# A change to a kernel

A Trainium2 kernel in raw Bass. Each change is traced through the code before it is run; then its result is given, and at the end why.

## The inputs

From the reference program:

~~~python
D_MODEL = 1024
BATCH = 1
SEQ = 256
DEPTH = 1
HEAD_DIM = 64
GRID_W = 64
NA_HEADS = 8
NA_KH_MAX = 8
NA_KW = 16
NA_QCB = NA_KW
NA_SPAN = 2 * NA_KW
SW_HEADS = 8
SW_KV_HEADS = 2
SW_WINDOW = 128
SW_BLOCK = 128
T5_BUCKETS = 32
T5_MAX_DIST = 128
FFN_HIDDEN = -(-8 * D_MODEL // (3 * 256)) * 256
A_W = NA_HEADS * HEAD_DIM
B_QW = SW_HEADS * HEAD_DIM
B_KVW = SW_KV_HEADS * HEAD_DIM
IN_WIDTHS = [A_W, A_W, A_W, B_QW, B_KVW, B_KVW, D_MODEL, D_MODEL]
IN_WIDTH = sum(IN_WIDTHS)
IN_SPLITS = list(np.cumsum(IN_WIDTHS)[:-1])
RMS_EPS = 1e-6
NEG_INF = -1e30
CHUNK = 64
MIX_WIDTH = D_MODEL
RET_WIDTH = MIX_WIDTH // 2
RWKV_WIDTH = MIX_WIDTH - RET_WIDTH
RET_HEADS = 4
RET_HEAD_DIM = RET_WIDTH // RET_HEADS
RWKV_HEAD_DIM = 64
RWKV_HEADS = RWKV_WIDTH // RWKV_HEAD_DIM
DECAY_LORA = 64
AAA_LORA = 64
GATE_LORA = 128
RWKV_COLS = 3 * RWKV_WIDTH + DECAY_LORA + AAA_LORA + GATE_LORA
IN_COLS = 4 * RET_WIDTH + RWKV_COLS
N_GROUPS = 4
EXPERTS_PER_GROUP = 8
TOP_K = 2
def setup_inputs(seed=0):
    out = dict(first_inputs(seed))
    for name, value in second_inputs(seed + 1).items():
        if name != "x":
            out[name + "_2"] = value
    return out
def setup_inputs(seed=0):
    import zlib
    import numpy as np
    out = dict(_drawn_inputs(seed))
    spreads = {}
    factors = {'q_norm_a': 3.502,
     'k_norm_a': 3.23,
     'q_norm_b': 4.144,
     'k_norm_b': 4.974,
     'sink_b': 6.514,
     't5_table': 3.097,
     'ret_gn_gain_2': 3.738,
     'rwkv_k_k_2': 3.939,
     'rwkv_gn_gain_2': 7.001,
     'norm2_gain_2': 2.877,
     'b_route_group_2': 8.0,
     'b_route_expert_2': 3.577,
     'final_norm_gain_2': 2.852}
    for name, (base, spread) in spreads.items():
        noise = np.random.default_rng([zlib.crc32(name.encode()), seed]).standard_normal(out[name].shape)
        drawn = base * np.exp(spread * noise) if base else spread * noise
        out[name] = __import__('jax').numpy.asarray(drawn.astype(out[name].dtype))
    for name, factor in factors.items():
        out[name] = (out[name] * factor).astype(out[name].dtype)
    return out
~~~

## The kernel

This version passes the check below. Parts that the changes do not touch are left out, as marked.

~~~python
from contextlib import ExitStack
import numpy as np
import concourse.bass as bass
from concourse import mybir
F32 = mybir.dt.float32
F32R = mybir.dt.float32r
I32 = mybir.dt.int32
ALU = mybir.AluOpType
ACT = mybir.ActivationFunctionType
AX = mybir.AxisListType.X
P = 128
T = 256
# ... lines 13 to 27 left out
RET_H, RET_D = 4, 128
# ... lines 29 to 33 left out
E = 32
EG = 4
CAP = 32
NG = E // EG
# ... lines 38 to 79 left out
def constants():
# ... lines 81 to 106 left out
    half = RET_D // 2
    inv = np.float32(10000.0) ** (-np.arange(half, dtype=np.float32) / np.float32(half))
# ... lines 109 to 120 left out
def t5_one_hot():
    rel = np.arange(-(T - 1), T + 1)
    half, exact = 16, 8
    n = np.abs(rel)
    large = exact + (np.log(np.maximum(n, 1) / exact) / np.log(128 / exact) * (half - exact)).astype(np.int32)
    bucket = (rel > 0) * half + np.where(n < exact, n, np.minimum(large, half - 1))
# ... lines 127 to 130 left out
def plan_fills():
# ... lines 132 to 181 left out
    for u in range(FFK // 2):
        for name in ("gate", "up"):
            if u == 0 and name == "up":
# ... lines 185 to 278 left out
def build(nc, A, out):
# ... lines 280 to 289 left out
    with ExitStack() as ctx:
        def sb(name, shape, dt=F32):
            return ctx.enter_context(nc.sbuf_tensor(name, shape, dt))
        def sem(name):
            return ctx.enter_context(nc.semaphore(name))
# ... lines 295 to 308 left out
        lora, gup, sig_g = (cst[:, slice(*HELD[n])] for n in ("lora", "gup", "gate"))
        tanh_w = cst[0:64, slice(*HELD["tanh"])]
# ... lines 311 to 319 left out
        def area(lay, name, *shape, of=None):
# ... lines 321 to 324 left out
            elif len(shape) == 3:
                v = v.rearrange("p (a b c) -> p a b c", a=shape[0], b=shape[1])
            elif len(shape) == 4:
# ... lines 328 to 391 left out
        quad = [piece(QUAD * n, EG, 4 * 512) for n in range(NQ)]
        quad = [[q[:, j] for j in range(EG)] for q in quad]
# ... lines 394 to 399 left out
        G, Gw = (area(LE, n, NT, EG, CAP, of=spent) for n in ("G", "Gw"))
# ... lines 401 to 407 left out
        GT_last = [GT_pair[j // 2].rearrange("p (j t q) -> p j t q", j=2, t=NT)[:, j % 2] for j in range(EG)]
# ... lines 409 to 418 left out
        def slot_of(place, j):
            lo = 2 * QUAD * place + SLOT * j
            return arena[:, lo:lo + SLOT]
# ... lines 422 to 435 left out
        lg, one1, one2 = (rt[:, lo:lo + 80].rearrange("p (t g e) -> p t g e", t=NT, g=5) for lo in (192, 272, 352))
# ... lines 437 to 439 left out
        e2, gp, w1, w2 = (rt[:, 598 + 2 * n:600 + 2 * n] for n in range(4))
# ... lines 441 to 479 left out
        eps_ready = sem("eps_ready")
        xn_ready = sem("xn_ready")
        diag_ready = sem("diag_ready")
        cross_copied = sem("cross_copied")
        gate_scaled = sem("gate_scaled")
        silu_done = sem("silu_done")
        h_scaled = sem("h_scaled")
        qk_ready = sem("qk_ready")
        max_ready = sem("max_ready")
        exp_ready = sem("exp_ready")
        gates_ready = sem("gates_ready")
        y_ready = sem("y_ready")
        lerp_ready = sem("lerp_ready")
        lora_act = sem("lora_act")
        keys_mixed = sem("keys_mixed")
        key_gate = sem("key_gate")
        sel_ready = sem("sel_ready")
        kk2_ready = sem("kk2_ready")
        kn_ready = sem("kn_ready")
        kn_first = sem("kn_first")
        scan_ready = sem("scan_ready")
        decay_ready = sem("decay_ready")
        rot_ready = sem("rot_ready")
        rw_ready = sem("rw_ready")
        x0_ready = sem("x0_ready")
        mixed_ready = sem("mixed_ready")
        group_ready = sem("group_ready")
        e2_ready = sem("e2_ready")
        route_ready = sem("route_ready")
        share_ready = sem("share_ready")
        share_step = sem("share_step")
        comb_ready = sem("comb_ready")
        count_ready = sem("count_ready")
        quad_in = [[sem(f"quad_in{n}_{k}") for k in range(4)] for n in range(NQ + 1)]
        quad_in.append([sem("x_place_in")])
        quad_in.append({j: sem(f"split_place_in{j}") for j in SPLIT})
        pieces_read = sem("pieces_read")
        onehot_ready = sem("onehot_ready")
        shares_ready = sem("shares_ready")
        at_copied = sem("at_copied")
        u_first = sem("u_first")
        y_first = sem("y_first")
        centre_ready = sem("centre_ready")
        merge_ready = sem("merge_ready")
        oh1_ready = sem("oh1_ready")
        gathered = sem("gathered")
        xg_ready = sem("xg_ready")
        silu_ready = sem("silu_ready")
        h_ready = sem("h_ready")
        gt_filled = sem("gt_filled")
# ... lines 530 to 535 stand in the diff
        out_ready_act = sem("out_ready_act")
        hT_filled = sem("hT_filled")
        hT_ready = sem("hT_ready")
        d0_ready = sem("d0_ready")
        d1_ready = sem("d1_ready")
        scattered = sem("scattered")
        shifted = sem("shifted")
        factor_ready = sem("factor_ready")
        out_ready = sem("out_ready")
        out_done = sem("out_done")
        rpb = A["rpb"]
        RPB = rpb.shape[1]
        rpb_copies = nc.dram_tensor("rpb_copies", (8, GRID_W, RPB), F32, kind="Internal").ap()
        t5_copies = nc.dram_tensor("t5_copies", (8, P, REL), F32, kind="Internal").ap()
        def kxn(w, lo, n):
            return w[:, lo:lo + n].rearrange("(k p) n -> p k n", p=P)
        units, uname = [], {}
        def unit(name, *parts):
            uname[name] = len(units)
            units.append(parts)
        w_in, w_in2 = A["w_in"], A["w_in_2"]
        for u in range(9):
            lo = 512 * u if u < 4 else (2048 if u == 4 else NQKV + 512 * (u - 5))
            n = 256 if u == 4 else 512
            unit(("p1", u), (0, DK, n, kxn(w_in, lo, n)))
        unit(("br", 0), (0, 4, D, kxn(A["w_branch_a"], 0, D)))
        unit(("br", 1), (0, 4, D, kxn(A["w_branch_b"], 0, D)))
        for n in range(2):
            unit(("wo", n), (0, DK, 512, kxn(A["w_out"], 512 * n, 512)))
        for u in range(FFK // 2):
            unit(("ffn", u), (0, DK, 256, kxn(A["w_gate"], 256 * u, 256)),
                 (2048, DK, 256, kxn(A["w_up"], 256 * u, 256)))
        for u in range(-(-FFK // 4)):
            kn = min(4, FFK - 4 * u)
            unit(("down", u), (0, kn, D, A["w_down"][512 * u:512 * u + kn * P, :].rearrange("(k p) n -> p k n", p=P)))
        unit(("rw", 3), (0, DK, 256, kxn(w_in2, 2048 + 1536, 256)))
        for u in (1, 0, 2):
            unit(("rw", u), (0, DK, 512, kxn(w_in2, 2048 + 512 * u, 512)))
        for u in range(4):
            unit(("p2", u), (0, DK, 512, kxn(w_in2, 512 * u, 512)))
        unit(("wo2", 0), (0, DK, 512, kxn(A["w_out_2"], 0, 512)))
        unit(("wo2", 1), (0, DK, 256, kxn(A["w_out_2"], 512, 256)), (2048, DK, 256, kxn(A["w_out_2"], 768, 256)))
        loads_so_far, unit_level = [0] * NSLOT, []
        for n, parts in enumerate(units):
            loads_so_far[n % NSLOT] += 16 * len(parts)
            unit_level.append(loads_so_far[n % NSLOT])
        last_fill = {}
        for u in range(9):
            last_fill[("p1", u)] = ("p1", u, 0 if u == 4 else 1)
        for br in range(2):
# ... lines 586 to 589 left out
        for u in range(FFK // 2):
            last_fill[("ffn", u)] = ("up", u, 1)
# ... lines 592 to 610 left out
        def halves(name, hi):
            for c in range(2):
                chunk(name, c, lambda of, c=c: wview(name, 0, of)[:, 4 * c:4 * c + 4, :], hi[c],
                      (*name, 1) if c else ("half", len(halved)))
# ... lines 615 to 631 left out
        for n in range(FFK):
            u, c = n // 2, n % 2
            chunk(("ffn", u), c, lambda of, u=u, c=c: wview(("ffn", u), c, of), ring[n % 4], (("gate", "up")[c], u, 1))
# ... lines 635 to 650 left out
        before, taken = [], {}
# ... lines 652 to 666 left out
            at_ = hi[at_ // (CHUNK // 2)] - hi[0] + at_ % (CHUNK // 2)
            return hi_r[hi][:, at_:at_ + n]
        def lo_cols(g, k, lo, n):
            return chunks[g][1](ring_r)[:, k, lo:lo + n]
        def wait_chunk_read(eng, g):
            if chunk_last[g] and chunk_last[g][0] == "half":
                eng.wait_ge(half_read, chunk_last[g][1] + 1)
            elif chunk_last[g]:
                wait_filled(eng, *chunk_last[g])
            else:
                name, c = next(key for key, n in chunk_of.items() if n == g)
                eng.wait_ge(down_read, 2 * name[1] + c + 1)
        def wait_split(eng, g):
            eng.wait_ge(lo_ready, g + 1)
        def wait_filled(eng, *key):
            eng.wait_ge(filled, index[key] + 1)
        def wait_emptied(eng, *key):
            eng.wait_ge(emptied[who_of[key]], turn[key] + 1)
        def bank(*key):
            return psum[:, index[key] % 8, :]
        def bank_pair(*key):
            n = index[(*key, 0)] % 8
            assert index[(*key, 1)] % 8 == n + 1
            return psum[:, n:n + 2, :].rearrange("p f (s t) -> p f s t", s=2)
        class Steps:
            def __init__(self, eng, s):
                self.eng, self.sem, self.n, self.drains = eng, s, 0, 0
            def link(self, ins):
                ins.then_inc(self.sem, 1)
                self.n += 1
                self.eng.wait_ge(self.sem, self.n)
            def empty_pair(self, who, ins, *key):
                for n in range(2):
                    assert who_of[(*key, n)] == who and turn[(*key, n)] == self.drains
                    self.drains += 1
                ins.then_inc(emptied[who], 2)
                self.eng.wait_ge(emptied[who], self.drains)
            def empty(self, who, ins, *key):
                assert who_of[key] == who and turn[key] == self.drains, (key, turn[key], self.drains)
                self.drains += 1
                ins.then_inc(emptied[who], 1)
                self.eng.wait_ge(emptied[who], self.drains)
        PARAMS_IN = 16
        ROWS_IN = 16 * 2
        LATER_IN = 16 * 5
        block = ctx.enter_context(nc.Block())
        moe_w = {"gate": A["w_gate_2"], "up": A["w_up_2"], "down": A["w_down_2"]}
        QUADS_PER_GROUP = 6
        ALLQ = NG * QUADS_PER_GROUP
        SPACED = ((2, 0), (2, 1), (2, 2), (NQ, 0), (NQ, 1), (3, 3), (3, 2))
        SETS = 2 * 3
        LAST = NG // 2 - 1
        ROUND_IN = 16 * (NG // 2) * SETS // 2
        RING_END = [[16 * (NG * 3 // 2 - 2)] * EG, [16 * (NG * 3 // 2 - 1)] * (EG - 1) + [16 * (NG * 3 // 2 - 2)]]
        def first_parts(at, i):
            if at == NQ + 2:
                return SPLIT[i]
            return [quad[at][i][:, 512 * n:512 * n + 512] for n in range(4)] if (at, i) in SPACED else [quad[at][i]]
        def ring_level(r, pair, s, j):
            place = s % 2
            in_pair = pair * (16 * SETS // 2)
            if isinstance(r, int):
                return in_pair + 16 * ((s - 1) // 2 if place else (s - 2) // 2)
            return r * ROUND_IN + in_pair + (RING_END[place][j] - ROUND_IN + 16 * (s // 2 + 1))
        GATHERS = ((6, (0, 1)), (5, (2, 3)), (7, (4, 5, 6, 7)))
        GATHERED_AT = ((0, 0), (0, 2), (1, 0))
        def bc(ap, n):
            return ap.unsqueeze(len(ap.shape)).to_broadcast([*ap.shape, n])
        @block.sync
        def _(sp):
            for t in range(NT):
                nc.sync.dma_start(x[:, t, :], A["x"][t * P:(t + 1) * P, :]).then_inc(x_in[t], 16)
            for n, parts in enumerate(units):
                if n >= NSLOT:
                    old = names[n - NSLOT]
                    if old in last_fill:
                        wait_filled(sp, *last_fill[old])
                    else:
                        sp.wait_ge(down_read, 2 * old[1] + 2)
                if n == 0:
                    off, k, w, src = parts[0]
                    for ks, landed in ((slice(0, 2), first_in[0]), (slice(2, 4), first_in[1]), (slice(4, 8), slot_in[0])):
                        nc.sync.dma_start(piece(off, k, w)[:, ks, :], src[:, ks, :]).then_inc(landed, 16)
                    continue
                for off, k, w, src in parts:
                    nc.sync.dma_start(piece((n % NSLOT) * SLOT + off, k, w), src).then_inc(slot_in[n % NSLOT], 16)
            def load_set(r, pair, s, read, js=range(EG)):
                gp, kind = s // 3, ("gate", "up", "down")[s % 3]
                e0 = pair * (2 * EG) + gp * EG
                w = moe_w[kind][e0:e0 + EG] if isinstance(e0, int) else moe_w[kind][bass.ds(e0, EG)]
                w = w.rearrange("j (p k) n -> p j (k n)", p=P)
                for j in js:
                    if read is not None:
                        sp.wait_ge(pieces_read, read[j] if isinstance(read, dict) else read + (j + 1))
                    nc.sync.dma_start(slot_of(s % 2, j), w[:, j, :]).then_inc(ring_in[s % 2][j], 16)
            def half_of(q, e):
                w = moe_w[("gate", "up", "down")[q // 2]][e].rearrange("(p k) n -> p (k n)", p=P)
                return w[:, 2048 * (q % 2):2048 * (q % 2) + 2048]
            def first_load(at, j, *steps, lo=0, hi=4):
                w, col = half_of(*held_in[at, j]), 0
                for n, part in enumerate(first_parts(at, j)):
                    if lo <= n < hi:
                        if steps:
                            wait_filled(sp, *steps[n])
                        nc.sync.dma_start(part, w[:, col:col + part.shape[1]]).then_inc(quad_in[at][j], 16)
                    col += part.shape[1]
            def moe_stream(r, first):
                if first:
                    inv = lambda *names: [("inv", *name) for name in names]
                    wait_filled(sp, "ro", NT - 1)
                    first_load(2, 0, ("natl", "K", 1), ("natl", "V", 1), ("vraw", 1), *inv(("P2", 1)))
                    first_load(2, 1, *inv(("P2T", 1), ("X1", 1), ("P4", 1), ("P4T", 1)))
                    wait_emptied(sp, "mat", "Aak", 1)
                    first_load(NQ, 0, *inv(("T16T", 0), ("Z1", 0), ("Z1", 1), ("X4", 1)))
                    first_load(3, 3, ("mat", "Arb", 1), *inv(("Z2", 0), ("Z2", 1)), ("mT", 0, 0))
                    sp.wait_ge(mixed_ready, 1)
                    first_load(2, 2, ("Q", 0), ("Q", 1), ("gn", 0), ("gn", 1))
                    first_load(NQ, 1, *inv(("TT", 0), ("TT", 1)), ("WT", 0), ("WT", 1))
                    first_load(3, 2, ("mat", "Ark", 1), ("St", 1), ("U", 2, 1), ("mT", 1, 0))
                    sp.wait_ge(mixed_ready, NT)
                    wait_filled(sp, "U", NCH - 1, 1)
                    first_load(2, 3)
                    wait_filled(sp, "Y", 1, 1)
                    first_load(3, 0)
                    first_load(3, 1)
                    sp.wait_ge(mixed_ready, 2 * NT)
                    first_load(NQ, 2)
                    first_load(1, 2)
                    first_load(NQ + 2, 3, hi=2)
                    wait_filled(sp, "wo2", 0, 1)
                    first_load(1, 0)
                    first_load(1, 1)
                    first_load(0, 3)
                    wait_filled(sp, "wo2", 1, 0)
                    first_load(1, 3)
                    first_load(0, 0)
                    wait_filled(sp, "wo2", 1, 1)
                    first_load(NQ + 2, 2)
                    first_load(NQ + 2, 3, lo=2)
                    first_load(0, 1)
                    first_load(0, 2)
                    wait_filled(sp, "logit", NT - 1)
                    first_load(NQ, 3)
                    sp.wait_ge(xn_ready, 2 * NT)
                    sp.wait_ge(scattered, 2 * NT)
                    first_load(NQ + 1, 0)
                    load_set(0, 0, 3, {2: 4}, (2,))
                    load_set(0, 0, 3, {0: 5}, (0,))
                    sp.wait_ge(pieces_read, 8 + 3)
                    nc.sync.dma_start(quad[EXTRA_AT[0]][EXTRA_AT[1]], half_of(*EXTRA)).then_inc(extra_in, 16)
                    load_set(0, 0, 3, {1: 6}, (1,))
                    load_set(0, 0, 4, {0: 13, 2: 16}, (0, 2))
                    load_set(0, 0, 3, {3: 22}, (3,))
                    load_set(0, 0, 4, {3: 14, 1: 20}, (3, 1))
                    load_set(0, 0, 5, 8 * 3 + 4)
# ... lines 822 to 829 stand in the diff
                    sp.wait_ge(pieces_read, LAST * 48 + 8 * (s - 2) + 4 + EG)
                    for n, (lo, hi) in enumerate(((0, 2048), (2048, 3072), (3072, 4096))):
                        nc.sync.dma_start(slot_of(s % 2, EG - 1)[:, lo:hi], w[:, lo:hi]).then_inc(last_in[n], 16)
                else:
                    sp.wait_ge(pieces_read, r * (4 * ALLQ))
                    for s in range(SETS):
                        load_set(r, 0, s, r * (4 * ALLQ) + 8 * (s - 2) + 4 if s > 1 else None)
                    with sp.Fori(1, NG // 2) as pair:
                        for s in range(SETS):
                            load_set(r, pair, s, r * (4 * ALLQ) + pair * 48 + 8 * (s - 2) + 4)
            moe_stream(0, True)
            sp.wait_ge(count_ready, 1)
            most = sp.value_load(cnt[0:1, 0:1], min_val=0, max_val=T)
            with sp.If(most > CAP):
                with sp.Fori(1, ROUNDS) as r:
                    with sp.If(most > r * CAP):
                        moe_stream(r, False)
            for part, (t, n) in enumerate(((0, 1), (0, 0), (1, 0))):
                sp.wait_ge(out_ready, part + 1)
                cols_ = slice(512 * n, 512 * n + 512)
                nc.sync.dma_start(out[t * P:(t + 1) * P, cols_], xn[:, t, cols_]).then_inc(out_done, 16)
            sp.wait_ge(out_done, 16 * 2 * NT)
        @block.gpsimd
        def _(pool):
            pool.wait_ge(rpb_copied, 16)
            for h in range(8):
                for half in range(2):
                    src = bass.AP(tensor=rpb_copies.tensor, offset=h * GRID_W * RPB + (5 - half) * 31 + 15,
                                  ap=[[RPB - 1, GRID_W], [31, 6], [1, GRID_W]])
                    nc.gpsimd.dma_start(biasA[64 * half:64 * half + 64, h], src).then_inc(biasA_in, 16)
            pool.wait_ge(t5_stored, 16)
            src = bass.AP(tensor=t5_copies.tensor, offset=P - 1, ap=[[REL - 1, P], [P * REL, 8], [1, EXT]])
            nc.gpsimd.dma_start(biasB, src).then_inc(biasB_in, 16)
            lo = COLS["norm3"][0]
            for a in range(8):
                nc.gpsimd.dma_start(gain3[16 * a:16 * a + 16, :],
                                    A["cols"][:, lo + a:lo + a + 1].rearrange("(b k) a -> b (k a)", k=DK),
                                    allow_slow_non_contiguous=True).then_inc(gain3_in, 16)
            steps = [0]
            def link(ins):
                ins.then_inc(share_step, 1)
                steps[0] += 1
                pool.wait_ge(share_step, steps[0])
            ptt = nc.gpsimd.tensor_tensor
            pool.wait_ge(share_ready, 1)
            link(ptt(w2, w1, e2, ALU.mult))
            pool.wait_ge(route_ready, 1)
            link(ptt(oh1, oh1, bc(w1, E), ALU.mult))
            link(ptt(oh2, oh2, bc(w2, E), ALU.mult))
            ptt(comb, oh1, oh2, ALU.add).then_inc(comb_ready, 1)
            pool.wait_ge(pieces_read, 8)
            nc.gpsimd.dma_start(final_gain, A["final_gain"].to_broadcast([P, D])).then_inc(gain_in, 16)
        @block.tensor
        def _(pe):
# ... lines 884 to 894 left out
            def mm_halves(o, lhs, rhs, start, stop):
                for r in (slice(0, 64), slice(64, 128)):
# ... lines 897 to 1113 left out
            for u in range(5):
# ... lines 1115 to 1118 left out
                elif u:
# ... lines 1120 to 1130 left out
            def scores(i):
# ... lines 1132 to 1135 left out
                for pair in range(2):
                    for par in range(2):
                        rows_ = slice(64 * par, 64 * par + 64)
# ... lines 1139 to 1216 left out
            for u in range(FFK // 2):
                for c, name in enumerate(("gate", "up")):
# ... lines 1219 to 1246 left out
            for c in RW_ORDER:
# ... lines 1248 to 1261 left out
                if c == 4:
                    banks = [begin("kn", h).rearrange("p (f t) -> p f t", f=2) for h in range(2)]
                    pe.wait_ge(kn_ready, 1)
                    for f in range(2):
                        if f:
                            pe.wait_ge(kn_first, 2)
                        for h in range(2):
                            r = slice(32 * (2 * h + f), 32 * (2 * h + f) + 32)
# ... lines 1270 to 1315 left out
            def head_rows(par):
                return slice(64 * par, 64 * par + 64)
            def tokens(t, c):
                return slice(P * t + CH * c, P * t + CH * c + CH)
# ... lines 1320 to 1353 left out
            for name, _ in INVERSE:
                lhs, rhs, needs = steps[name]
                for t in range(NT):
                    b = begin("inv", name, t).rearrange("p (i q) -> p i q", i=8)
                    for need in needs:
                        if need == "mat A":
                            wait_emptied(pe, "mat", "A", 1)
                        elif need == "merge16":
                            pe.wait_ge(merge_ready, 1)
                        elif need == "merge32":
                            pe.wait_ge(merge_ready, 2)
                        elif need == "X0":
# ... lines 1366 to 1392 left out
            def state_add(b, c, side, right):
                t, r = c // 2, slice(64 * (c % 2), 64 * (c % 2) + 64)
# ... lines 1395 to 1550 left out
            mm_halves(b[:, 0:E], con("before"), selr[:, 0, :], True, True)
            mm_halves(b[:, E:2 * E], con("ones"), selr[:, 0, :], True, False)
            end(mm_halves(b[:, E:2 * E], con("before"), selr[:, 1, :], False, True))
            b = begin("count")
            for t in range(NT):
                ins = mm_halves(b[:, 0:E], con("ones"), selr[:, t, :], t == 0, t == NT - 1)
# ... lines 1557 to 1566 left out
            def last_downs(s, set_ready):
                banks = [MB[4], MB[7], MB[6], MB[5]]
                def scatter(j, c, t):
                    r = slice(32 * c, 32 * c + 32)
                    return mm(ybank[t, c // 2][:, 256 * (c % 2):256 * (c % 2) + 256], GT_last[j][r, t, :], d_last[j][r],
                              start=False, stop=False, skip_group_check=True)
                for j in range(EG):
                    if j == 2:
                        pe.wait_ge(gt_ready, NG)
                    elif j == 3:
                        pe.wait_ge(gt_second_ready, 1)
                    for k in range(4):
                        if j == EG - 1:
                            pe.wait_ge(last_in[(0, 0, 1, 2)[k]], 16)
                        elif k == 0:
                            set_ready(s, j)
                        w = slot_of(s % 2, j)
                        for c in range(4):
                            at_ = 1024 * k + 256 * c
                            ins = mm(psum[32 * c:32 * c + 32, banks[j], 0:256], hhT[:, k, 32 * j:32 * j + 32], w[:, at_:at_ + 256],
                                     start=k == 0, stop=k == 3, skip_group_check=True)
                        if k == 1:
                            ins.then_inc(pieces_read, 1)
                    if j == 0:
                        ins.then_inc(down0_filled, 1)
                        pe.wait_ge(gt_ready, NG)
                        pe.wait_ge(d0_ready, NG)
                    else:
                        ins.then_inc(pieces_read, 1)
                        if j == 1:
                            pe.wait_ge(d1_ready, NG)
                        else:
                            pe.wait_ge(quarters_ready, j - 1)
                    for c, t in ((0, 0), (2, 0), (1, 1), (3, 1)):
                        ins = scatter(j, c, t)
                        if (j, c) == (0, 0):
                            ins.then_inc(pieces_read, 1)
                    ins.then_inc(scatter_opened, 1)
                    pe.wait_ge(scatter_opened, j + 1)
                    for c, t in ((1, 0), (3, 0), (0, 1), (2, 1)):
                        ins = scatter(j, c, t)
                        if j == EG - 1:
                            ins.then_inc(scattered, 1)
            def moe_group(r, pair, gp, final=False):
                n = r * NG + pair * 2 + gp
                base = r * (4 * ALLQ) + pair * 48 + gp * 24
                first = isinstance(n, int) and n == 0
                def set_ready(s, j):
                    pe.wait_ge(ring_in[s % 2][j], ring_level(r, pair, s, j))
                def half_ready(m, half, j):
                    if first and (2 * m + half, j) == EXTRA:
                        pe.wait_ge(extra_in, 16)
                    elif first:
                        at, i = CELL[2 * m + half, j]
# ... lines 1621 to 1626 stand in the diff
                    return slot_of((3 * gp + m) % 2, j)[:, 2048 * half + lo:2048 * half + lo + 512]
                def gather(step):
                    bank_, ks = GATHERS[step]
                    b = psum[:, MB[bank_], :].rearrange("p (k s) -> p k s", k=4)
                    for k in ks:
                        for t in range(NT):
                            ins = mm(b[:, k - ks[0], :], xn[:, t, k * P:(k + 1) * P],
                                     G[:, t].rearrange("p e s -> p (e s)"), start=t == 0, stop=t == NT - 1)
                    ins.then_inc(gathered, 1)
                pe.wait_ge(onehot_ready, n + 1)
                gather(0)
                gather(1)
                for m in range(2):
                    for half in range(2):
                        if m == 0 and half == 1:
                            if isinstance(n, int) and n == 0:
                                wait_emptied(pe, "count")
                            gather(2)
                        for k in range(4):
                            if m == 0 and (half, k) in GATHERED_AT:
                                pe.wait_ge(xg_ready, 3 * n + GATHERED_AT.index((half, k)) + 1)
                            for j in range(EG):
                                if k == 0:
                                    half_ready(m, half, j)
                                ins = mm(psum[32 * j:32 * j + 32, MB[4 + m], :], xg[:, 4 * half + k, 32 * j:32 * j + 32],
                                         weights(m, half, j, 512 * k), start=half == 0 and k == 0,
                                         stop=half == 1 and k == 3, skip_group_check=True)
                                if k == 3:
                                    ins.then_inc(pieces_read, 1)
                pe.wait_ge(shares_ready, n + 1)
                if final:
                    turn_shares(MB[6], 0).then_inc(gt_filled, 1)
                else:
                    b = psum[:, MB[6], 0:2 * P].rearrange("p (t q) -> p t q", t=NT)
                    for t in range(NT):
                        ins = tr(b[:, t, :], Gw[:, t].rearrange("p e s -> p (e s)"), ident)
                    ins.then_inc(gt_filled, 1)
                pe.wait_ge(h_ready, n + 1)
                b = psum[:, MB[7], :].rearrange("p (k s) -> p k s", k=4)
                for k in range(4):
                    ins = tr(b[:, k, :], hh[:, k * P:(k + 1) * P], ident)
                ins.then_inc(hT_filled, 1)
                if final:
                    turn_shares(MB[5], 2).then_inc(gt_second_filled, 1)
                pe.wait_ge(hT_ready, n + 1)
                if final:
                    last_downs(3 * gp + 2, set_ready)
                    return
                def down(j, k, half):
                    at_ = 1024 * (k % 2) + 512 * half
                    return mm(psum[32 * j:32 * j + 32, MB[4 + half], :], hhT[:, k, 32 * j:32 * j + 32],
                              weights(2, k // 2, j, at_), start=k == 0, stop=k == 3, skip_group_check=True)
                for k in range(2):
                    for half in range(2):
                        for j in range(EG):
                            if k == 0 and half == 0:
                                half_ready(2, 0, j)
                            ins = down(j, k, half)
                            if k == 1 and half == 1:
                                ins.then_inc(pieces_read, 1)
                for half in range(2):
                    for k in range(2, 4):
                        for j in range(EG):
                            if k == 2 and half == 0:
                                half_ready(2, 1, j)
                            ins = down(j, k, half)
                            if k == 3 and half == 1:
                                ins.then_inc(pieces_read, 1)
                    if half == 0:
                        ins.then_inc(down0_filled, 1)
                pe.wait_ge(gt_ready, n + 1)
                for half in range(2):
                    pe.wait_ge((d0_ready, d1_ready)[half], n + 1)
                    for t in range(NT):
                        ins = mm(ybank[t, half], GT[:, t, :], dd[:, half, :], start=False, stop=False, skip_group_check=True)
                        ins.then_inc(scattered, 1)
            def moe_round(r):
                if isinstance(r, int):
# ... lines 1705 to 1707 left out
                    with pe.Fori(0, NG // 2 - 1) as pair:
                        moe_group(r, pair, 1)
                        moe_group(r, pair + 1, 0)
                else:
                    with pe.Fori(0, NG // 2) as pair:
                        for gp in range(2):
                            moe_group(r, pair, gp)
            def last_group():
                moe_group(0, NG // 2 - 1, 1, final=True)
# ... lines 1717 to 1728 left out
        def _(act):
# ... lines 1730 to 1755 left out
            def first_high(n, made):
                high, view, _ = hi_view(0)
                ks = slice(2 * n, 2 * n + 2)
# ... lines 1759 to 1897 left out
            for u in range(FFK // 2):
# ... lines 1899 to 1906 left out
                wait_filled(act, "up", u, 1)
                fn(hTl[:, 2 * u:2 * u + 2, :], bank_pair("up", u)[:, :, 1], ACT.Copy).then_inc(cross_copied, 1)
# ... lines 1909 to 2022 left out
            for c in range(NCH):
# ... lines 2024 to 2026 left out
                r = slice(64 * (c % 2), 64 * (c % 2) + 64)
# ... lines 2028 to 2052 left out
            for t in range(NT):
                fn(e4[:, t, :], e4[:, t, :], ACT.Exp, accum_out=gp[:, t:t + 1]).then_inc(exp_ready, 1)
            act.wait_ge(e2_ready, 1)
            fn(e2, e2, ACT.Exp).then_inc(exp_ready, 1)
            def moe_group(r, pair, gp):
                n = r * NG + pair * 2 + gp
                base = r * (4 * ALLQ) + pair * 48 + gp * 24
                act.wait_ge(pieces_read, base + 8)
# ... lines 2061 to 2065 left out
            def moe_round(r):
                with act.Fori(0, NG // 2) as pair:
                    for gp in range(2):
                        moe_group(r, pair, gp)
# ... lines 2070 to 2072 left out
            with act.If(most > CAP):
                with act.Fori(1, ROUNDS) as r:
                    with act.If(most > r * CAP):
                        moe_round(r)
                        act.wait_ge(scattered, r * (4 * NG) + (4 + 4 * NG))
                        fn(st[:, 12:13], eps_col[:, 0:1], ACT.Copy)
            fn(warm[:], eps_col[:, 0:1], ACT.Sqrt)
            for t in range(NT):
                act.wait_ge(scattered, 4 * NG + 2 * (t + 1))
# ... lines 2082 to 2094 left out
        def _(dve):
# ... lines 2096 to 2127 left out
            def resid_low(n, j):
# ... lines 2129 to 2131 left out
                cols_ = slice(2 * j, 2 * j + 2)
                tt(low[:, cols_, :], v_[:, cols_, :], high[:, cols_, :].bitcast(F32), ALU.subtract).then_inc(feat_lo, 1)
# ... lines 2134 to 2138 left out
            def norm_T():
# ... lines 2140 to 2149 left out
                def first_low(n, before, made):
                    high, view_, part = hi_view(0)
                    ks = slice(2 * n, 2 * n + 2)
# ... lines 2153 to 2265 left out
            for br in range(2):
# ... lines 2267 to 2269 left out
                for n in range(2):
# ... lines 2271 to 2282 left out
                    elif br:
# ... lines 2284 to 2286 left out
                    elif n == 0:
# ... lines 2288 to 2310 left out
            for u in range(FFK // 2):
# ... lines 2312 to 2317 left out
                wait_filled(dve, "up", u, 1)
                dve.wait_ge(cross_copied, 2 * u + 2)
                h = hTl[:, 2 * u:2 * u + 2, :]
                v.empty_pair("dve", tt(h, h, bank_pair("up", u)[:, :, 0], ALU.add), "up", u)
# ... lines 2322 to 2512 left out
                roots[0] += 1
                dve.wait_ge(root_ready, roots[0])
                link(nc.vector.reciprocal(rw_q[t], rw_q[t]))
                link(tt(per(y), per(y), bc(rw_q[t], 64), ALU.mult))
                link(tt(y, y, gnat[:, t, :], ALU.mult))
                tt(xn[:, t, 512:1024], y, bonus_v[:, t, :], ALU.add).then_inc(mixed_ready, 1)
            for c in range(NCH):
                r = slice(64 * (c % 2), 64 * (c % 2) + 64)
                wait_filled(dve, "U", c, 0)
                empty(nc.vector.tensor_copy(Un[r, c // 2, 0, :], bank("U", c, 0)[r, 0:256]), "U", c, 0)
                if c == 0:
                    gated_bonus(0)
                if c < NCH - 1:
                    if c:
                        link(tt(S[c + 1], S[c], bc(PC[:, :, c], 64), ALU.mult))
                    if c == 1:
                        for par in range(2):
                            masked(ArkT, "Ark", "mle", par)
                    if c == 2:
                        low_moved("mT", 1, 0)
                    wait_filled(dve, "St", c)
                    b = bank("St", c)[:, 0:256].rearrange("p (i v) -> p i v", v=64)
                    if c == 0:
                        empty(nc.vector.tensor_copy(S[1], b), "St", 0)
                    else:
                        empty(tt(S[c + 1], S[c + 1], b, ALU.add), "St", c)
                    if c == 1:
                        gated_bonus(1)
                    else:
                        gated_gain(c // 2)
            rw_square(0)
            rw_scale(0)
            rw_square(1)
            rw_scale(1)
            for t in range(NT):
                low_moved("mT", t, 1)
            low_part(chunk_of[("wo2", 1), 0])
            for n in range(4):
                wait_filled(dve, "wo2", n // 2, n % 2)
                xs = x[:, :, 256 * n:256 * n + 256]
                empty(tt(xs, xs, bank("wo2", n // 2, n % 2).rearrange("p (t n) -> p t n", t=NT), ALU.add), "wo2", n // 2, n % 2)
                if n:
                    resid_gain(3, n - 1)
                if n == 0:
                    low_part(chunk_of[("wo2", 1), 1])
            resid_gain(3, 3)
            flat5 = lambda m: m.rearrange("p t g e -> p (t g) e")
            link(nc.vector.memset(lg[:, :, 0, 0:4], NEG))
            for t in range(NT):
                s = inverse(3, t)
                wait_filled(dve, "logit", t)
                o = lg[:, t].rearrange("p g e -> p (g e)")[:, 4:40]
                empty(stt(o, bank("logit", t)[:, 0:36], s, row("brt"), ALU.mult, ALU.add), "logit", t)
            def first_max(dst, mx, then=None):
                link(red(mx, flat5(lg), AX, ALU.max))
                link(tt(flat5(dst), flat5(lg), bc(mx, 8), ALU.is_equal))
                if then:
                    then()
                link(tt(flat5(dst), flat5(dst), con("desc").unsqueeze(1).to_broadcast([P, NT * 5, 8]), ALU.mult))
                link(red(cm, flat5(dst), AX, ALU.max))
                link(tt(flat5(dst), flat5(dst), bc(cm, 8), ALU.is_equal))
            by5 = lambda m: m.rearrange("p (t g) -> p t g", t=NT)
            by_group = lambda m: m.rearrange("p t (g e) -> p t g e", g=4)
            first_max(one1, m1, lambda: tt(e4, lg[:, :, 0, 4:8], by5(m1)[:, :, 0:1].to_broadcast([P, NT, 4]), ALU.subtract)
                      .then_inc(group_ready, 1))
            chosen = one1[:, :, 0, 4:8]
            link(stt(flat5(lg), flat5(one1), 3 * NEG, flat5(lg), ALU.mult, ALU.add))
            first_max(one2, m2, lambda: tt(by_group(oh1), one1[:, :, 1:5], bc(chosen, 8), ALU.mult).then_inc(oh1_ready, 1))
            link(tt(by_group(oh2), one2[:, :, 1:5], bc(chosen, 8), ALU.mult))
            dve.wait_ge(oh1_ready, 1)
            tt(selr, oh1, oh2, ALU.add).then_inc(route_ready, 1)
            link(tt(m2, m2, m1, ALU.subtract))
            m2g = by5(m2)[:, :, 1:5]
            link(tt(m2g, m2g, chosen, ALU.mult))
            red(e2, m2g, AX, ALU.add).then_inc(e2_ready, 1)
            wait_filled(dve, "rank")
            dve.wait_ge(route_ready, 1)
            empty(stt(rank, bank("rank")[:, 0:NT * E].rearrange("p (t e) -> p t e", t=NT), CHOSEN, selr, ALU.add, ALU.mult), "rank")
            def one_hot(es):
                slots = con("slot").unsqueeze(1).unsqueeze(1).to_broadcast([P, NT, EG, CAP])
                tt(G, slots, rank[:, :, es].unsqueeze(3).to_broadcast([P, NT, EG, CAP]), ALU.is_equal).then_inc(onehot_ready, 1)
            one_hot(slice(0, EG))
            wait_filled(dve, "count")
            empty(red(rt[:, 606:607], bank("count")[:, 0:E], AX, ALU.max), "count")
            nc.vector.tensor_copy(cnt[:, 0:1], rt[:, 606:607]).then_inc(count_ready, 1)
            dve.wait_ge(exp_ready, 16 + NT + 1)
            link(stt(w1, e2, 1.0, gp, ALU.add, ALU.mult))
            nc.vector.reciprocal(w1, w1).then_inc(share_ready, 1)
            def moe_group(r, pair, gp_, final=False):
                n = r * NG + pair * 2 + gp_
                base = r * (4 * ALLQ) + pair * 48 + gp_ * 24
                e0 = pair * (2 * EG) + gp_ * EG
                es = slice(e0, e0 + EG) if isinstance(e0, int) else bass.ds(e0, EG)
                def gathered_part(step):
                    bank_, ks = GATHERS[step]
                    lo, nk = ks[0], len(ks)
                    dve.wait_ge(gathered, 3 * n + step + 1)
                    tt(xg[:, lo:lo + nk, :], psum[:, MB[bank_], 0:P * nk].rearrange("p (k s) -> p k s", k=nk),
                       bc(gain3[:, lo:lo + nk], P), ALU.mult).then_inc(xg_ready, 1)
                if not isinstance(n, int) or n:
                    one_hot(es)
                gathered_part(0)
                gathered_part(1)
                dve.wait_ge(onehot_ready, n + 1)
                dve.wait_ge(comb_ready, 1)
                tt(Gw, G, comb[:, :, es].unsqueeze(3).to_broadcast([P, NT, EG, CAP]), ALU.mult).then_inc(shares_ready, 1)
                gathered_part(2)
                dve.wait_ge(pieces_read, base + 16)
# ... lines 2621 to 2625 left out
                if final:
# ... lines 2627 to 2629 left out
                    for j, bank_, ready in ((1, MB[7], d1_ready), (2, MB[6], quarters_ready), (3, MB[5], quarters_ready)):
                        dve.wait_ge(pieces_read, base + 16 + 2 * (j + 1))
# ... lines 2632 to 2634 left out
                dve.wait_ge(pieces_read, base + 24)
                nc.vector.tensor_copy(dd[:, 1, :], psum[:, MB[5], :]).then_inc(d1_ready, 1)
            def moe_round(r):
                if isinstance(r, int):
                    moe_group(r, 0, 0)
                    held_count.append(dve.value_load(cnt[0:1, 0:1], min_val=0, max_val=T))
                    with dve.Fori(0, NG // 2 - 1) as pair:
                        moe_group(r, pair, 1)
                        moe_group(r, pair + 1, 0)
                    moe_group(r, NG // 2 - 1, 1, final=True)
                else:
                    with dve.Fori(0, NG // 2) as pair:
# ... lines 2647 to 2653 left out
            with dve.If(most > CAP):
                with dve.Fori(1, ROUNDS) as r:
                    with dve.If(most > r * CAP):
# ... lines 2657 to 2660 left out
                        dve.wait_ge(scattered, r * (4 * NG) + (4 + 4 * NG))
                        nc.vector.memset(rt[:, 608:609], 0.0)
            dve.wait_ge(gain_in, 16)
            def gained(t, n):
                cols_ = slice(512 * n, 512 * n + 512)
                tt(xn[:, t, cols_], psum[:, MB[2 * t + n], :], final_gain[:, cols_], ALU.mult).then_inc(tail_gained, 1)
# ... lines 2667 to 2673 left out
            dve.wait_ge(scattered, 4 * NG + 4)
# ... lines 2675 to 2685 left out
def kernel(**inputs):
# ... lines 2687 to 2714 left out
    A = {k: nc.dram_tensor(f"in_{k}", a.shape, F32, kind="ExternalInput").ap() for k, a in arrays.items()}
# ... lines 2716 to 2719 left out
~~~

## The check

Each version is built for the chip and then run in the instruction-level simulator with its race detector on. The run must end, and the outputs must be finite and agree with the reference within bounds. A version can fail by a data race, a semaphore race, a deadlock, NaN or inf, wrong values, a read of memory that it has not written, or a refusal by the build. The simulator fills memory that was never written with NaN and refuses most reads of bytes that still belong to an earlier tile.

## Change 1, to the kernel above

~~~diff
--- before.py
+++ after.py
@@ -530,6 +530,7 @@
         gt_ready = sem("gt_ready")
         last_in = [sem(f"last_in{k}") for k in range(3)]
         extra_in = sem("extra_in")
+        up_half_in = [sem(f"up_half_in{j}") for j in range(EG)]
         ring_in = [[sem(f"ring_in{n}_{j}") for j in range(EG)] for n in range(2)]
         tail_square = sem("tail_square")
         tail_gained = sem("tail_gained")
@@ -822,8 +823,16 @@
                     with sp.Fori(1, LAST) as pair:
                         for s in range(SETS):
                             load_set(0, pair, s, pair * 48 + 8 * (s - 2) + 4)
-                    for s in range(SETS - 1):
+                    for s in range(SETS - 2):
                         load_set(0, LAST, s, LAST * 48 + 8 * (s - 2) + 4)
+                    s = SETS - 2
+                    w = moe_w["up"][E - EG:E].rearrange("j (p k) n -> p j (k n)", p=P)
+                    for half in range(2):
+                        cols_ = slice(2048 * half, 2048 * half + 2048)
+                        for j in range(EG):
+                            if half == 0:
+                                sp.wait_ge(pieces_read, LAST * 48 + 8 * (s - 2) + 4 + j + 1)
+                            nc.sync.dma_start(slot_of(s % 2, j)[:, cols_], w[:, j, cols_]).then_inc((ring_in[s % 2], up_half_in)[half][j], 16)
                     s = SETS - 1
                     load_set(0, LAST, s, LAST * 48 + 8 * (s - 2) + 4, range(EG - 1))
                     w = moe_w["down"][E - 1].rearrange("(p k) n -> p (k n)", p=P)
@@ -1621,6 +1630,8 @@
                         pe.wait_ge(quad_in[at][i], 16 * len(first_parts(at, i)))
                     elif half == 0:
                         set_ready(3 * gp + m, j)
+                    elif final and m == 1:
+                        pe.wait_ge(up_half_in[j], 16)
                 def weights(m, half, j, lo):
                     if first:
                         return first_held(2 * m + half, j, lo)
~~~

### Trace

1. The diff, in order.
 - Hunk 1: four new semaphores, `up_half_in[0..3]`.
 - Hunk 2 (sync queue): the last pair's loop of `load_set` shortens from s = 0..4 to s = 0..3. Set s = 4 is written out by hand as eight DMAs. Columns 0:2048 of `slot_of(0, j)` go on `ring_in[0][j]`, columns 2048:4096 on `up_half_in[j]`.
 - Hunk 3 (tensor queue): `half_ready` gains a branch, `elif final and m == 1`, that waits for `up_half_in[j]` at 16.

2. Is the hand-written set the same weights? E = 32, EG = 4, NG = 8, SETS = 6, LAST = 3. In `load_set(0, 3, 4, ...)`, gp = 4 // 3 = 1 and kind = index 1, "up". There e0 = 3*8 + 4 = 28, so the slice was 28:32. The new source is `moe_w["up"][E - EG:E]`, also 28:32, with the same `"j (p k) n -> p j (k n)"`. Each expert has 1024*512 elements, or 4096 per partition, and the two `cols_` slices are 0:2048 and 2048:4096. Together they cover every column once. Destination and source are both [128, 2048] with 128 partitions outermost and a contiguous last dim, both F32. The neighbouring `slot_of(...)[:, lo:hi], w[:, lo:hi]` has the same form of slicing. No cast and no accumulate is involved, so the sync queue may issue them.

3. Could either write overtake the last reads of the slot? Place 0 was filled by s = 2, the down weights of pair 3, gp 0. That group has base = 144. Its PE increments are 8 for m = 0, 8 for m = 1, four at `k == 1 and half == 1`, and four at `k == 3 and half == 1`. Expert j's final read of the slot therefore raises `pieces_read` to 144 + 20 + j + 1 = 165 + j. The new wait is 3*48 + 8*2 + 4 + j + 1 = 165 + j, for j = 0..3: 165, 166, 167, 168. Half 0 of each slot is guarded exactly.
 The half-1 DMAs have no wait of their own. They come after the whole half-0 loop, whose last wait was 168, in the same sync instruction stream. The sequencer has passed that wait before issuing any of them, so all s = 2 reads are over. The Trainium skill (DMA page) warns that two DMAs on one queue are not ordered; here the two halves write disjoint columns, so no order is needed between them.

4. Does the ring semaphore still mean what PE takes it to mean? For r = 0, pair = 3, s = 4, `ring_level` gives 3*48 + 16*((4 - 2)//2) = 144 + 16 = 160. Place 0 receives sets 2 and 4 steps apart: twelve place-0 sets in the round, two of them (s = 0 and s = 2 of pair 0) held elsewhere, so ten fills, 160. The half-0 DMA supplies the tenth 16, as the full load did. The count agrees with `RING_END[0]`, 16*(12 - 2) = 160.
 Can an earlier and a later DMA in flight on one semaphore mix, which the DMA page warns of? The s = 2 fill brought it to 144 + 0 = 144, and PE waited for 144 before reading, then incremented `pieces_read`, on which SP waited before issuing. The earlier fill is complete, so 160 needs all 16 of half 0. Had half 1 used `ring_in` too, 176 would break later rounds; it does not.

5. Which bytes does PE read under which wait? The final group is called with r = 0, pair = 3, gp = 1, so n = 7, `first` is false and `final` is true. In `moe_group`, m = 1, half = 0, k = 0 takes `elif half == 0` and waits for `ring_in[0][j]` at 160. `weights(1, 0, j, 512*k)` returns slot columns 512k to 512k + 512, at most 2048. None of the half-1 columns is touched.
 At m = 1, half = 1, k = 0 the new branch waits for `up_half_in[j]` at 16, before the first `mm` of that j. The reads then are 2048 + 512k to at most 4096. Trips k = 1..3 follow on the same queue for the same j. For m = 0, half = 1, neither branch fires: set s = 3 is a whole load through `load_set`, covered by its half-0 wait, as `range(SETS - 2)` still includes s = 3.
 Does `half_ready(2, 1, j)` run in the final group? No: `last_downs(...)` and `return` come first. There s = 5, place 1, with its own `ring_in` and `last_in` waits.

6. Could the group that is not final read s = 4 without the new wait? `moe_group(r, pair + 1, 0)` and `moe_group(r, pair, 1)` in `Fori(0, 3)` cover gp 1 for pairs 0, 1, 2. SP loads pair 0 by explicit calls partly left out, and pairs 1 and 2 in `sp.Fori(1, LAST)` with whole sets. Only pair 3, gp 1 sees the split load, and it is the only call with `final=True`.

7. Deadlock? SP's waits for s = 4 end at 168, reached when group 6 finishes its down product. SP then issues half 1 with no wait and moves on to s = 5, whose waits are 144 + 24 + 4 + j + 1 = 173 + j. PE reaches 172 + j + 1 at gate half 1 of group 7 (base 168), needing only s = 3, already issued. PE then waits for halves of s = 4, both issued before SP stands at 173. No cycle.

8. Overflow rounds. `moe_stream(r, False)` first waits for `pieces_read` at 192r. In round 0 the final group contributes 16 plus two per expert in `last_downs`, 24, giving 192. PE passed the `up_half_in` waits before those increments, so the half-1 writes have landed before place 0 is refilled. `up_half_in` is used once, outside any loop, and never cleared; `ring_in[0]` levels in later rounds start from the unchanged 160.

9. Names and resources. `s`, `w`, `half` and `cols_` are local to `moe_stream`; `w` is reassigned before its next use there, the last load of s = 5, and `half_of` is another name. `(ring_in[s % 2], up_half_in)[half][j]` with s = 4 picks `ring_in[0][j]` or `up_half_in[j]`. The Trainium skill (overview) gives 256 semaphores per core. The printed names come to about a hundred with the nested lists; lines 441 to 479 are partly left out, so the exact total cannot be formed, though 39 lines would have to hold very many to reach the limit. No SBUF or PSUM is added.

10. Weighing. The riskiest new access is the unguarded half-1 write into columns 2048:4096, closed by the preceding `sp.wait_ge` at 168. Its read is closed by `pe.wait_ge(up_half_in[j], 16)`. Data, levels and later rounds agree. The forecast is a pass, with the semaphore total as the only small unknown.

Verdict before the run: it passes the check (chance of passing: 95 in 100).

### Result

The version passed the check. It also gave the right result on a Trainium2 chip.

## Why change 1 passed

A near version failed with a semaphore race:

~~~text
SemaphoreRace: PE (I-5984) waits for semaphore $219 ring_in0_0 >= 160, which can be met by SP (I-448) (incremented it to 160) and also by SP (I-455) (incremented it to 176): on hardware the wait may pass after either.
~~~

From that version to this one:

~~~diff
--- before.py
+++ after.py
@@ -531,4 +531,5 @@
         last_in = [sem(f"last_in{k}") for k in range(3)]
         extra_in = sem("extra_in")
+        up_half_in = [sem(f"up_half_in{j}") for j in range(EG)]
         ring_in = [[sem(f"ring_in{n}_{j}") for j in range(EG)] for n in range(2)]
         tail_square = sem("tail_square")
@@ -718,5 +719,5 @@
         LAST = NG // 2 - 1
         ROUND_IN = 16 * (NG // 2) * SETS // 2
-        RING_END = [[16 * (NG * 3 // 2 - 1)] * EG, [16 * (NG * 3 // 2 - 1)] * (EG - 1) + [16 * (NG * 3 // 2 - 2)]]
+        RING_END = [[16 * (NG * 3 // 2 - 2)] * EG, [16 * (NG * 3 // 2 - 1)] * (EG - 1) + [16 * (NG * 3 // 2 - 2)]]
         def first_parts(at, i):
             if at == NQ + 2:
@@ -832,5 +833,5 @@
                             if half == 0:
                                 sp.wait_ge(pieces_read, LAST * 48 + 8 * (s - 2) + 4 + j + 1)
-                            nc.sync.dma_start(slot_of(s % 2, j)[:, cols_], w[:, j, cols_]).then_inc(ring_in[s % 2][j], 16)
+                            nc.sync.dma_start(slot_of(s % 2, j)[:, cols_], w[:, j, cols_]).then_inc((ring_in[s % 2], up_half_in)[half][j], 16)
                     s = SETS - 1
                     load_set(0, LAST, s, LAST * 48 + 8 * (s - 2) + 4, range(EG - 1))
@@ -1631,5 +1632,5 @@
                         set_ready(3 * gp + m, j)
                     elif final and m == 1:
-                        pe.wait_ge(ring_in[(3 * gp + m) % 2][j], RING_END[(3 * gp + m) % 2][j])
+                        pe.wait_ge(up_half_in[j], 16)
                 def weights(m, half, j, lo):
                     if first:
@@ -2574,6 +2575,4 @@
                 o = lg[:, t].rearrange("p g e -> p (g e)")[:, 4:40]
                 empty(stt(o, bank("logit", t)[:, 0:36], s, row("brt"), ALU.mult, ALU.add), "logit", t)
-            link(nc.vector.memset(lg[:, :, 0, 4:5], 50.0))
-            link(nc.vector.memset(lg[:, :, 1, 5:6], 50.0))
             def first_max(dst, mx, then=None):
                 link(red(mx, flat5(lg), AX, ALU.max))
~~~

The place that could most easily break is PE's half-0 wait on the split set, `set_ready` at `ring_level(0, 3, 4, j)` = 144 + 16 = 160. It holds because half 1 signals elsewhere: `.then_inc((ring_in[s % 2], up_half_in)[half][j], 16)`. `ring_in[0][j]` then gets one last fill, from 144 to 160. PE reads columns 2048:4096 only after `pe.wait_ge(up_half_in[j], 16)`.

The near version put both halves on `ring_in[s % 2][j]`, ending at 176, with `RING_END` raised to match. It also held two `memset` lines on `lg` that this version lacks; the reported race, at the wait for 160 in round 0, does not depend on them. Its message says PE (I-5984) waits for `ring_in0_0 >= 160`, met by SP (I-448), reaching 160, and SP (I-455), reaching 176. These are likely the half-0 and half-1 loads of j = 0, with no wait between them that depends on half 0 landing. The DMA skill page gives the rule: two DMAs in flight sharing a semaphore can pass a wait before the first has fully landed, since the later one's engine completions fill the count. The message enforces the same rule.

Overwriting is also safe: the last half-0 wait, 168, precedes every half-1 DMA, so all s = 2 reads are finished. `RING_END[0]` is 16 × 10 = 160, matching ten ring fills.

The trace in hindsight. The forecast was right. Step 4 decided it, with step 5 for the second wait. Step 4 is false in "sets 2 and 4 steps apart": place 0 takes s = 0, 2, 4, always 2 apart. Its "176 would break later rounds" fits only `RING_END` at 160; the near version raised that to 176 and still raced, at the wait for 160 in round 0, which the step did not name. Step 6 is false in "partly left out": the explicit pair 0 loads are all printed, up to `load_set(0, 0, 5, 8 * 3 + 4)`, directly before the lines in the diff. Step 9 guessed over left-out lines: "would have to hold very many to reach the limit". The message numbers `ring_in0_0` $219 before the four additions; if numbering follows declaration, the last printed semaphore, `out_done`, is about $242 of 256, so room was much thinner. The passing build settles that doubt. The other counts (165 + j, 168, 173 + j, 192) recount correctly.

To carry over. When one DMA load is split into two that are in flight together and the consumer waits for the first alone, check that the second increments a different semaphore; adjusting the final level does not protect the intermediate wait.
